# A change to a kernel

A Trainium2 kernel in Tile. Each change is traced through the code before it is run; then its result is given, and at the end why.

## The inputs

From the reference program:

~~~python
D_MODEL = 2048
BATCH = 1
SEQ = 256
DEPTH = 2
GRID_W = 64
HEAD_DIM = 128
MIX_WIDTH = D_MODEL
EPS = 1e-6
A_WIDTH = MIX_WIDTH // 2
A_GROUPS = 8
A_GROUP_DIM = A_WIDTH // A_GROUPS
CHUNK = 128
B_WIDTH = MIX_WIDTH - A_WIDTH
HYENA_ORDER = 2
HYENA_EMB = 33
HYENA_BANDS = (HYENA_EMB - 1) // 2
HYENA_FFN = 64
HYENA_TARGET = 1e-2
HYENA_FAST = 0.3
HYENA_SLOW = 1.5
AB_IN = 2 * A_WIDTH + (HYENA_ORDER + 1) * B_WIDTH
C_WIDTH = MIX_WIDTH // 2
C_HEADS = C_WIDTH // HEAD_DIM
NA_KH = 8
NA_KW = 16
D_WIDTH = MIX_WIDTH - C_WIDTH
D_HEADS = 8
D_HALF = D_WIDTH // (2 * D_HEADS)
Q_BLOCK = 128
ROPE_THETA = 10000.0
CD_IN = 3 * C_WIDTH + 3 * D_WIDTH
D_FF = 256 * ((8 * D_MODEL // 3 + 255) // 256)
N_EVEN = (DEPTH + 1) // 2
N_ODD = DEPTH // 2
kernel_name = 'hybrid_gmlp_hyena_natten_diffattn_encoder'
_first_inputs = setup_inputs
~~~

The reference program's inputs, by name, type and shape:

~~~text
x: float32 [1, 256, 2048]
norm_mix: float32 [2, 2048]
norm_ffn: float32 [2, 2048]
w_out: float32 [2, 2048, 2048]
ffn_up: float32 [2, 2048, 11264]
ffn_conv_w: float32 [2, 3, 11264]
ffn_conv_b: float32 [2, 11264]
ffn_down: float32 [2, 5632, 2048]
final_norm: float32 [2048]
ab_w_in: float32 [1, 2048, 5120]
a_vnorm: float32 [1, 1024]
a_ws: float32 [1, 8, 128, 128]
a_bs: float32 [1, 8, 128]
b_conv_w: float32 [1, 3, 3072]
b_conv_b: float32 [1, 3072]
b_filt_w1: float32 [1, 33, 64]
b_filt_b1: float32 [1, 64]
b_filt_w2: float32 [1, 64, 64]
b_filt_b2: float32 [1, 64]
b_filt_w3: float32 [1, 64, 4096]
b_filt_freq: float32 [1, 2, 64]
b_skip: float32 [1, 2, 1024]
cd_w_in: float32 [1, 2048, 6144]
c_rpb: float32 [1, 8, 15, 31]
d_lambda: float32 [1, 4, 64]
d_subln: float32 [1, 128]
~~~

## The kernel

This version passes the check below.

~~~python
import math
from collections import deque
from contextlib import ExitStack
import numpy as np
import concourse.bass as bass
import concourse.tile as tile
from concourse import mybir
from concourse.masks import make_identity
from concourse._compat import with_exitstack
F32 = mybir.dt.float32
BF16 = mybir.dt.bfloat16
F32R = mybir.dt.float32r
AF = mybir.ActivationFunctionType
ALU = mybir.AluOpType
AX = mybir.AxisListType
PSUM = bass.MemoryType.PSUM
P = 128
T = 256
NT = 2
D = 2048
NB = 512
KT = D // P
FF = 5632
EPS = 1e-6
AW = 1024
HALF = 512
MAGIC = 12582912.0
TWO_PI = 2.0 * math.pi
C1 = 6.28125
C2 = float(np.float32(TWO_PI - C1) - np.float32(0))
C2 = float((np.float32(C2).view(np.int32) & np.int32(-4096)).view(np.float32))
C3 = TWO_PI - C1 - C2
PI_LIM = 3.1415925
LAM_INIT = 0.8 - 0.6 * math.exp(-0.3 * 1)
FFN_HALVES = [(0, 6), (6, 11)]
OUT_PARTS = [(0, 12), (12, 4)]
N_RAW = 4
N_SPLIT = 4
CK = 2
LEAD_DMA = 6
LEAD_SPLIT = 2
LC_WAIT = 3
def bc(ap, pos, n):
    u = ap.unsqueeze(pos)
    shape = list(u.shape)
    shape[pos] = n
    return u.to_broadcast(shape)
@with_exitstack
def trunk(ctx: ExitStack, tc: tile.TileContext, A, out, dbg=None):
    nc = tc.nc
    ACT, DVE, PE, POOL = nc.scalar, nc.vector, nc.tensor, nc.gpsimd
    cp = ctx.enter_context(tc.tile_pool(name="cp", bufs=1))
    wp = ctx.enter_context(tc.tile_pool(name="wp", bufs=1))
    ep = ctx.enter_context(tc.tile_pool(name="ep", bufs=1))
    ps = ctx.enter_context(tc.tile_pool(name="ps", bufs=1, space=PSUM))
    uid = [0]
    def nm(s):
        uid[0] += 1
        return f"{s}{uid[0]}"
    def acc_tile():
        return ps.tile([P, NB], F32, tag="acc", name=nm("acc"), bufs=4)
    def tp_tile():
        return ps.tile([P, NB], F32, tag="tp", name=nm("tp"), bufs=4)
    def dump(key, ap):
        if dbg is not None and key in dbg:
            nc.gpsimd.dma_start(dbg[key], ap)
    chunks = []
    def plan(w, k0, nk, c0):
        for k in range(k0, k0 + nk, CK):
            chunks.append((w, k, c0))
    def plan_block(w, c0):
        plan(w, 0, KT, c0)
    w_in = [A["ab_w_in"], A["cd_w_in"]]
    IN0 = [AW, AW + NB, 0, NB]
    for h in range(2):
        IN0 += [2048 + s * 1024 + h * HALF for s in range(3)]
    IN1 = []
    for base in (0, 3072):
        for g in range(2):
            IN1 += [base + s * 1024 + g * NB for s in (2, 0, 1)]
    for layer, cols in enumerate((IN0, IN1)):
        for c0 in cols:
            plan_block(w_in[layer], c0)
        for k0, nk in OUT_PARTS:
            for n in range(4):
                plan(A["w_out"][layer], k0, nk, n * NB)
        for b0, b1 in FFN_HALVES:
            for b in range(b0, b1):
                plan_block(A["ffn_up"][layer], b * NB)
                plan_block(A["ffn_up"][layer], FF + b * NB)
            for n in range(4):
                plan(A["ffn_down"][layer], 4 * b0, 4 * (b1 - b0), n * NB)
    raws, splits = {}, {}
    st = {"dma": 0, "split": 0, "use": 0}
    def issue_dma(i):
        w, k, c0 = chunks[i]
        r = wp.tile([P, CK, NB], F32, tag="raw", name=nm("raw"), bufs=N_RAW)
        nc.sync.dma_start(
            r, w[k * P:(k + CK) * P, c0:c0 + NB].rearrange("(k p) c -> p k c", p=P))
        raws[i] = r
    def issue_split(i):
        r = raws.pop(i)
        wh = wp.tile([P, CK, NB], F32R, tag="wh", name=nm("wh"), bufs=N_SPLIT)
        wl = wp.tile([P, CK, NB], F32R, tag="wl", name=nm("wl"), bufs=N_SPLIT)
        ACT.copy(wh, r)
        DVE.tensor_tensor(wl, r, wh.bitcast(F32), ALU.subtract)
        splits[i] = (wh, wl)
    def feed(i):
        with tc.high_priority():
            while st["dma"] < min(len(chunks), i + LEAD_DMA):
                issue_dma(st["dma"])
                st["dma"] += 1
            while st["split"] < min(len(chunks), i + LEAD_SPLIT):
                issue_split(st["split"])
                st["split"] += 1
    soon, later = deque(), deque()
    BLOCKED = object()
    def step(q):
        for task in list(q):
            try:
                if next(task) is not BLOCKED:
                    return
            except StopIteration:
                q.remove(task)
                return
    def between():
        if soon:
            for _ in range(len(soon)):
                step(soon)
        elif later:
            step(later)
    def settle(upto=None):
        while soon:
            step(soon)
        while later and (upto is None or upto in later):
            step(later)
    def gemm(xs, w, k0, c0):
        accs = [acc_tile() for _ in range(NT)]
        n = len(xs)
        for j in range(0, n, CK):
            i = st["use"]
            st["use"] += 1
            feed(i)
            assert chunks[i][1:] == (k0 + j, c0), (chunks[i], k0, j, c0)
            wh, wl = splits.pop(i)
            for q in range(CK):
                xh, xl = xs[j + q]()
                for t in range(NT):
                    ts_ = slice(t * P, (t + 1) * P)
                    first, last = j + q == 0, j + q == n - 1
                    PE.matmul(accs[t], lhsT=xh[:, ts_], rhs=wh[:, q], start=first, stop=False)
                    PE.matmul(accs[t], lhsT=xh[:, ts_], rhs=wl[:, q], start=False, stop=False)
                    mm = PE.matmul(accs[t], lhsT=xl[:, ts_], rhs=wh[:, q], start=False, stop=last)
            with tc.issue_after(mm.ins):
                if j + CK < n:
                    between()
                elif later:
                    step(later)
        return accs
    class Parts:
        def __init__(self, h, l):
            self.h, self.l, self.done = h, l, set()
        def tile(self, k):
            def get():
                assert k in self.done, k
                return self.h[:, k], self.l[:, k]
            return get
        def tiles(self, n):
            return [self.tile(k) for k in range(n)]
        def wrote(self, k, n=1):
            self.done.update(range(k, k + n))
    def mm3(o, ah, al, bh, bl, start, stop):
        PE.matmul(o, lhsT=ah, rhs=bh, start=start, stop=False)
        PE.matmul(o, lhsT=ah, rhs=bl, start=False, stop=False)
        PE.matmul(o, lhsT=al, rhs=bh, start=False, stop=stop)
    def split_to(hi, lo, src):
        ACT.copy(hi, src)
        DVE.tensor_tensor(lo, src, hi.bitcast(F32), ALU.subtract)
    x_sb = cp.tile([P, NT, D], F32, tag="x", name="x_sb")
    def load_x(n):
        nc.sync.dma_start(
            x_sb[:, :, n * NB:(n + 1) * NB],
            A["x"][:, n * NB:(n + 1) * NB].rearrange("(t p) c -> p t c", p=P))
    gains = cp.tile([P, 4, KT], F32, tag="gains", name="gains")
    with tc.high_priority():
        nc.sync.dma_start(gains, A["gains"])
        for n in range(4):
            load_x(n)
            if n < 2:
                for _ in range(2):
                    issue_dma(st["dma"])
                    st["dma"] += 1
    ident = cp.tile([P, P], F32, tag="ident", name="ident")
    make_identity(nc, ident)
    nhalf = cp.tile([P, 16], F32, tag="nhalf", name="nhalf")
    POOL.memset(nhalf, -0.5)
    ones = cp.tile([P, 1], F32, tag="ones", name="ones")
    POOL.memset(ones, 1.0)
    hth = cp.tile([P, KT, T], F32R, tag="hth", name="hth")
    htl = cp.tile([P, KT, T], F32R, tag="htl", name="htl")
    def rsqrt_to(dst, ssq, n, width):
        m = ep.tile([P, width], F32, tag="rsq", name=nm("rsq"), bufs=2)
        DVE.tensor_scalar(m, ssq, 1.0 / n, EPS, op0=ALU.mult, op1=ALU.add)
        POOL.tensor_tensor(dst, m, nhalf[:, :width], ALU.pow)
    def e_tile():
        return ep.tile([P, NB], F32, tag="e", name=nm("e"), bufs=3)
    def junk_tile():
        return ep.tile([P, NB], BF16, tag="junk", name=nm("junk"), bufs=1)
    class Norm:
        def __init__(self, gi):
            self.gi = gi
            self.ss = ep.tile([P, NT, 4], F32, tag="ss", name=nm("ss"), bufs=2)
            self.h = Parts(hth, htl)
        def squares(self, n):
            for t in range(NT):
                ACT.activation(junk_tile(), x_sb[:, t, n * NB:(n + 1) * NB], AF.Square,
                               accum_out=self.ss[:, t, n:n + 1])
        def turn(self, n):
            for j in range(2):
                tp = tp_tile().rearrange("p (k t) -> p k t", k=2)
                for q in range(2):
                    kt = 4 * n + 2 * j + q
                    for t in range(NT):
                        PE.transpose(tp[:, q, t * P:(t + 1) * P],
                                     x_sb[:, t, kt * P:(kt + 1) * P], ident)
                for q in range(2):
                    kt = 4 * n + 2 * j + q
                    g = gains[:, self.gi, kt:kt + 1]
                    self.last = ACT.activation(hth[:, kt], tp[:, q], AF.Copy, scale=g)
                    DVE.scalar_tensor_tensor(htl[:, kt], tp[:, q], g, hth[:, kt].bitcast(F32),
                                             op0=ALU.mult, op1=ALU.subtract)
                    self.h.wrote(kt)
        def turn_soon(self, n):
            def run():
                self.turn(n)
                yield
            soon.append(run())
        def finish(self):
            s = ep.tile([P, NT], F32, tag="ssum", name=nm("ssum"), bufs=2)
            DVE.tensor_reduce(s, self.ss, AX.X, ALU.add)
            self.rs = ep.tile([P, NT], F32, tag="rs", name=nm("rs"), bufs=2)
            rsqrt_to(self.rs, s, D, NT)
    def add_residual(accs, n):
        for t in range(NT):
            xs = x_sb[:, t, n * NB:(n + 1) * NB]
            DVE.tensor_tensor(xs, accs[t], xs, ALU.add)
    def evac(accs, rs):
        es = []
        for t in range(NT):
            e = e_tile()
            ACT.activation(e, accs[t], AF.Copy, scale=rs[:, t:t + 1])
            es.append(e)
        return es
    def transposed(es):
        tps = []
        for j in range(2):
            tp = tp_tile().rearrange("p (k t) -> p k t", k=2)
            for q in range(2):
                f = 2 * j + q
                for t in range(NT):
                    PE.transpose(tp[:, q, t * P:(t + 1) * P], es[t][:, f * P:(f + 1) * P], ident)
            tps.append(tp)
        return tps
    def dwconv(es, cw, base, dst):
        tps = transposed(es)
        for f in range(4):
            tp = tps[f // 2][:, f % 2]
            w = cw[:, base + f]
            d = dst[:, f]
            ACT.activation(d, tp, AF.Identity, bias=w[:, 3:4], scale=w[:, 1:2])
            DVE.scalar_tensor_tensor(d[:, 1:T], tp[:, 0:T - 1], w[:, 0:1], d[:, 1:T],
                                     op0=ALU.mult, op1=ALU.add)
            DVE.scalar_tensor_tensor(d[:, 0:T - 1], tp[:, 1:T], w[:, 2:3], d[:, 0:T - 1],
                                     op0=ALU.mult, op1=ALU.add)
    def out_proj(layer, mix, waits, norm):
        for part, (k0, nk) in enumerate(OUT_PARTS):
            settle(waits[part])
            xs = [mix[k // 4].tile(k % 4) for k in range(k0, k0 + nk)]
            for n in range(4):
                accs = gemm(xs, A["w_out"][layer], k0, n * NB)
                add_residual(accs, n)
                if part == 1:
                    norm.squares(n)
                    norm.turn_soon(n)
    def ffn(layer, pre, norm, each):
        with tc.tile_pool(name=f"ffn{layer}", bufs=1) as fp:
            g = Parts(fp.tile([P, 24, T], F32R, tag="gth", name=nm("gth")),
                      fp.tile([P, 24, T], F32R, tag="gtl", name=nm("gtl")))
            cw = fp.tile([P, 2 * FF // P, 4], F32, tag="cw", name=nm("cw"))
            nc.gpsimd.dma_start(cw, A["ffn_conv"][layer])
            pair = []
            def glu(es, s, c0, k):
                d = fp.tile([P, 4, T], F32, tag=f"cv{s}", name=nm("cv"), bufs=2)
                dwconv(es, cw, c0 // P, d)
                pair.append(d)
                if s == 0:
                    ACT.activation(d, d, AF.Silu)
                else:
                    gt, vt = pair
                    pair.clear()
                    DVE.tensor_tensor(gt, gt, vt, ALU.mult)
                    split_to(g.h[:, k:k + 4], g.l[:, k:k + 4], gt)
                    g.wrote(k, 4)
                yield
            for part, (b0, b1) in enumerate(FFN_HALVES):
                g.done.clear()
                for b in range(b0, b1):
                    for s in range(2):
                        c0 = s * FF + b * NB
                        accs = gemm(pre.h.tiles(KT), A["ffn_up"][layer], 0, c0)
                        if part == 0 and b == 0 and s == 0:
                            pre.finish()
                        soon.append(glu(evac(accs, pre.rs), s, c0, 4 * (b - b0)))
                for n in range(4):
                    accs = gemm(g.tiles(4 * (b1 - b0)), A["ffn_down"][layer], 4 * b0, n * NB)
                    add_residual(accs, n)
                    if part == 1:
                        norm.squares(n)
                        each(n)
            settle()
    def layer0(pre, norm):
        with ExitStack() as es_:
            mp = es_.enter_context(tc.tile_pool(name="mix0", bufs=1))
            def mt(shape, tag, dt=F32, bufs=1):
                return mp.tile(shape, dt, tag=tag, name=nm(tag), bufs=bufs)
            def mix_tile(i):
                return Parts(mt([P, 4, T], f"mh{i}", F32R), mt([P, 4, T], f"ml{i}", F32R))
            mix = [mix_tile(i) for i in range(3)]
            w_in = A["ab_w_in"]
            fsm = mt([P, 4], "fsm")
            nc.scalar.dma_start(fsm, A["filt_small"])
            w1 = mt([33, 64], "w1")
            nc.scalar.dma_start(w1, A["b_filt_w1"])
            w2 = mt([64, P], "w2")
            nc.scalar.dma_start(w2, A["filt_w2"])
            zt = mt([33, T], "ko")
            nc.scalar.dma_start(zt, A["filt_z"])
            fh = mt([P, 4, P], "fh", F32R)
            fl = mt([P, 4, P], "fl", F32R)
            gh = mt([P, 4, T], "gh", F32R)
            gl = mt([P, 4, T], "gl", F32R)
            for tl, key in ((fh, "dft_f_hi"), (fl, "dft_f_lo"), (gh, "dft_g_hi"), (gl, "dft_g_lo")):
                nc.gpsimd.dma_start(tl, A[key])
            hcw = mt([P, 24, 4], "hcw")
            nc.gpsimd.dma_start(hcw, A["hy_conv"])
            skip = mt([P, 2, 8], "skip")
            nc.gpsimd.dma_start(skip, A["hy_skip"])
            avg = mt([P, AW], "w")
            nc.gpsimd.dma_start(avg, A["a_vnorm"].partition_broadcast(P))
            wst = mt([P, 8, P], "tm")
            nc.gpsimd.dma_start(wst, A["a_wst"])
            bst = mt([P, 8], "bst")
            nc.gpsimd.dma_start(bst, A["a_bst"])
            CQ = 256
            hs = mt([P, T], "hs")
            hd = mt([P, T], "hd")
            def filt_mlp():
                h = zt
                for i, w in enumerate((w1, w2)):
                    r = P if i else 64
                    pt = tp_tile()[:r, :T]
                    PE.matmul(pt, lhsT=w, rhs=h, start=True, stop=True)
                    a = mt([r, T], "uv")
                    DVE.tensor_scalar(a, pt, fsm[:r, i:i + 1], fsm[:r, 2 + i:3 + i],
                                      op0=ALU.add, op1=ALU.mult)
                    m = mt([r, T], "zh")
                    DVE.tensor_scalar(m, a, 1.0 / TWO_PI, MAGIC, op0=ALU.mult, op1=ALU.add)
                    DVE.tensor_scalar(m, m, MAGIC, None, op0=ALU.subtract)
                    for c in (C1, C2, C3):
                        DVE.scalar_tensor_tensor(a, m, -c, a, op0=ALU.mult, op1=ALU.add)
                    DVE.tensor_scalar(a, a, PI_LIM, -PI_LIM, op0=ALU.min, op1=ALU.max)
                    h = hs if i else mt([64, T], "zl")
                    ACT.activation(h, a, AF.Sin)
                    yield
                    yield
                DVE.memset(hs[64:, 0:1], 0.0)
                DVE.tensor_scalar(hd[:64], hs[:64], -1.0, None, op0=ALU.mult)
                DVE.tensor_copy(hd[64:], hs[64:])
            def forward(ah, al, per):
                pe, po = (tp_tile().rearrange("p (j c) -> p j c", j=2) for _ in range(2))
                for p, o in ((1, po), (0, pe)):
                    for r in range(2):
                        i = (p, r) if per else (p,)
                        mm3(o[:, r], fh[:, 2 * p + r], fl[:, 2 * p + r],
                            ah[(slice(None),) + i], al[(slice(None),) + i], True, True)
                return pe, po
            def butterfly(pe, po, dst):
                t = mt([P, 2, CQ], "ko")
                ACT.copy(t, po)
                DVE.tensor_tensor(dst[:, 0], pe, t, ALU.add)
                DVE.tensor_tensor(dst[:, 1], pe, t, ALU.subtract)
            def filt_unit(half, order, kq, rn):
                for pc in range(2):
                    c0 = half * HALF + pc * CQ
                    win = mt([P, 2, CQ], "uh")
                    nc.scalar.dma_start(win, A["decay"][:, :, c0:c0 + CQ])
                    w3 = mt([P, CQ], "ul")
                    nc.scalar.dma_start(w3, A["filt_w3"][:, order, c0:c0 + CQ])
                    sd = mt([P, 2, 2, CQ], "uv")
                    sdh = mt([P, 2, 2, CQ], "zh", F32R)
                    sdl = mt([P, 2, 2, CQ], "zl", F32R)
                    ha = mt([P, CQ], "ha")
                    has = []
                    for p in range(2):
                        pt = tp_tile().rearrange("p (j c) -> p j c", j=2)
                        for j, h in enumerate((hs, hd)):
                            PE.matmul(pt[:, j], lhsT=h[:, p * P:(p + 1) * P], rhs=w3,
                                      start=True, stop=True)
                        DVE.tensor_tensor(sd[:, p], pt, bc(win[:, p], 1, 2), ALU.mult)
                        split_to(sdh[:, p], sdl[:, p], sd[:, p])
                        ab = mt([P, 2, CQ], "ko")
                        ACT.activation(ab, sd[:, p], AF.Abs)
                        has.append(ab[:, 0] if p else ha)
                        DVE.tensor_tensor(has[p], ab[:, 0], ab[:, 1], ALU.max)
                    yield
                    yield
                    pn = tp_tile()
                    for q in range(2):
                        for p in range(2):
                            PE.matmul(pn[:, q:q + 1], lhsT=has[p][:, q * P:(q + 1) * P], rhs=ones,
                                      start=p == 0, stop=p == 1)
                    nrm = mt([P, 2], "nrm")
                    DVE.tensor_scalar(nrm, pn[:, :2], 256.0, None, op0=ALU.mult)
                    DVE.reciprocal(rn[:, 2 * pc:2 * pc + 2], nrm)
                    pe, po = forward(sdh, sdl, True)
                    butterfly(pe, po, kq[pc])
                    yield
            def long_conv(half, order, u, kq, rn, dst):
                def back(pc, wh, wl):
                    py = tp_tile().rearrange("p (q s) -> p q s", q=2)
                    for q in range(2):
                        cs = slice(q * P, (q + 1) * P)
                        for i, r in ((0, 0), (1, 0), (0, 1), (1, 1)):
                            mm3(py[:, q], wh[:, i, r, cs], wl[:, i, r, cs],
                                gh[:, 2 * i + r], gl[:, 2 * i + r], i + r == 0, i + r == 2)
                        f = 2 * pc + q
                        ACT.activation(dst[:, f], u[:, f], AF.Copy,
                                       scale=skip[:, order, 4 * half + f:4 * half + f + 1])
                        dv = dst[:, f].rearrange("p (s two) -> p two s", two=2)
                        DVE.scalar_tensor_tensor(dv, py[:, q].rearrange("p (two s) -> p two s", two=2), rn[:, f:f + 1], dv,
                                                 op0=ALU.mult, op1=ALU.add)
                for pc in range(2):
                    uh = mt([P, 2, CQ], "uh", F32R)
                    ul = mt([P, 2, CQ], "ul", F32R)
                    tu = tp_tile().rearrange("p (j c) -> p j c", j=2)
                    for q in range(2):
                        uv_ = u[:, 2 * pc + q].rearrange("p (s two) -> p two s", two=2)
                        for p in range(2):
                            PE.transpose(tu[:, p, q * P:(q + 1) * P], uv_[:, p], ident)
                    split_to(uh, ul, tu)
                    yield
                    pe, po = forward(uh, ul, False)
                    uv = mt([P, 2, 2, CQ], "uv")
                    butterfly(pe, po, uv)
                    k = kq[pc]
                    w = mt([P, 2, 2, CQ], "w")
                    tm = mt([P, 2, 2, CQ], "tm")
                    DVE.tensor_tensor(tm, k, uv, ALU.mult)
                    DVE.tensor_tensor(w[:, :, 0], tm[:, :, 0], tm[:, :, 1], ALU.add)
                    DVE.tensor_tensor(tm[:, :, 0], k[:, :, 0], uv[:, :, 1], ALU.mult)
                    DVE.tensor_tensor(tm[:, :, 1], k[:, :, 1], uv[:, :, 0], ALU.mult)
                    DVE.tensor_tensor(w[:, :, 1], tm[:, :, 0], tm[:, :, 1], ALU.subtract)
                    wh = mt([P, 2, 2, CQ], "zh", F32R)
                    wl = mt([P, 2, 2, CQ], "zl", F32R)
                    split_to(wh, wl, w)
                    for _ in range(LC_WAIT):
                        yield
                    back(pc, wh, wl)
                    yield
            def spatial(n, gu, gv):
                for j in range(2):
                    sp = tp_tile().rearrange("p (g t c) -> p g t c", g=2, t=2)
                    for q in range(2):
                        g = 2 * j + q
                        PE.matmul(sp[:, q], lhsT=wst[:, 4 * n + g],
                                  rhs=gv[:, :, g * P:(g + 1) * P], start=True, stop=True)
                        us = gu[:, :, g * P:(g + 1) * P]
                        DVE.scalar_tensor_tensor(us, sp[:, q], bst[:, 4 * n + g:4 * n + g + 1], us,
                                                 op0=ALU.add, op1=ALU.mult)
                yield
                yield
                for j, tp in enumerate(transposed([gu[:, t] for t in range(NT)])):
                    split_to(mix[n].h[:, 2 * j:2 * j + 2], mix[n].l[:, 2 * j:2 * j + 2], tp)
                mix[n].wrote(0, 4)
                yield
            later.append(filt_mlp())
            kqs, rns = {}, {}
            def filt(half, order, tags):
                kq = [mt([P, 2, 2, CQ], tg) for tg in tags]
                rn = mt([P, 4], f"rn{half}{order}")
                kqs[half, order], rns[half, order] = kq, rn
                yield from filt_unit(half, order, kq, rn)
            later.append(filt(0, 0, ("ka0", "ka1")))
            later.append(filt(0, 1, ("kb0", "kb1")))
            later.append(filt(1, 0, ("mh3", "ml3")))
            gvs = []
            ssv = mt([P, NT, 2], "ssv")
            for n in range(2):
                accs = gemm(pre.h.tiles(KT), w_in, 0, AW + n * NB)
                if n == 0:
                    pre.finish()
                gv = mt([P, NT, NB], ("cx0", "cx1")[n])
                for t in range(NT):
                    ACT.activation(gv[:, t], accs[t], AF.Gelu, scale=pre.rs[:, t:t + 1])
                    ACT.activation(junk_tile(), gv[:, t], AF.Square, accum_out=ssv[:, t, n:n + 1])
                gvs.append(gv)
            sv = mt([P, NT], "sv")
            DVE.tensor_reduce(sv, ssv, AX.X, ALU.add)
            rsv = mt([P, NT], "rsv")
            rsqrt_to(rsv, sv, AW, NT)
            for n in range(2):
                for t in range(NT):
                    DVE.scalar_tensor_tensor(gvs[n][:, t], gvs[n][:, t], rsv[:, t:t + 1],
                                             avg[:, n * NB:(n + 1) * NB],
                                             op0=ALU.mult, op1=ALU.mult)
            for n in range(2):
                accs = gemm(pre.h.tiles(KT), w_in, 0, n * NB)
                gu = mt([P, NT, NB], "cx2")
                for t in range(NT):
                    ACT.activation(gu[:, t], accs[t], AF.Gelu, scale=pre.rs[:, t:t + 1])
                later.appendleft(spatial(n, gu, gvs[n]))
            mix.append(None)
            def conv_task(es, s, half, cx):
                d = mt([P, 4, T], f"cx{s}")
                dwconv(es, hcw, s * 8 + half * 4, d)
                cx[("u", 0) if s == 0 else s] = d
                yield
            def filt_late(half, order, tags):
                while (0, 0) not in convolved:
                    yield BLOCKED
                yield from filt(half, order, tags)
            def order_task(half, order, cx):
                while ("u", order) not in cx:
                    yield BLOCKED
                u = cx["u", order]
                yield from long_conv(half, order, u, kqs[half, order], rns[half, order], u)
                convolved.add((half, order))
                while order + 1 not in cx:
                    yield BLOCKED
                d = cx[order + 1]
                DVE.tensor_tensor(d, d, u, ALU.mult)
                if order == 0:
                    cx["u", 1] = d
                else:
                    if half == 1:
                        mix[3] = mix_tile(3)
                    m = mix[2 + half]
                    split_to(m.h, m.l, d)
                    m.wrote(0, 4)
                yield
            cxs = [{}, {}]
            convolved = set()
            mark = order_task(0, 1, cxs[0])
            later.append(order_task(0, 0, cxs[0]))
            later.append(filt_late(1, 1, ("ka0", "ka1")))
            later.append(mark)
            later.append(order_task(1, 0, cxs[1]))
            later.append(order_task(1, 1, cxs[1]))
            for half in range(2):
                for s in range(3):
                    accs = gemm(pre.h.tiles(KT), w_in, 0, 2048 + s * 1024 + half * HALF)
                    soon.append(conv_task(evac(accs, pre.rs), s, half, cxs[half]))
            out_proj(0, mix, (mark, None), norm)
    def layer1(pre, norm):
        with ExitStack() as es_:
            mp = es_.enter_context(tc.tile_pool(name="mix1", bufs=1))
            def mt(shape, tag, dt=F32, bufs=1):
                return mp.tile(shape, dt, tag=tag, name=nm(tag), bufs=bufs)
            mix = [Parts(mt([P, 4, T], f"mh{i}", F32R), mt([P, 4, T], f"ml{i}", F32R))
                   for i in range(4)]
            w_in = A["cd_w_in"]
            rope = mt([P, NT, 2, 64], "rope")
            nc.gpsimd.dma_start(rope, A["rope"])
            sub = mt([P, 1], "sub")
            nc.gpsimd.dma_start(sub, A["d_subln"].rearrange("(p o) -> p o", o=1))
            subs = mt([P, 1], "subs")
            DVE.tensor_scalar(subs, sub, 1.0 - LAM_INIT, None, op0=ALU.mult)
            lp = mt([P, 2, 2, 64], "lp")
            nc.gpsimd.dma_start(lp, A["d_lambda"].partition_broadcast(P))
            lpr = mt([P, 2, 64], "lpr")
            DVE.tensor_tensor(lpr, lp[:, :, 0], lp[:, :, 1], ALU.mult)
            le = mt([P, 2], "le")
            DVE.tensor_reduce(le, lpr, AX.X, ALU.add)
            ACT.activation(le, le, AF.Exp)
            lam = mt([P, 1], "lam")
            DVE.tensor_tensor(lam, le[:, 0:1], le[:, 1:2], ALU.subtract)
            DVE.tensor_scalar(lam, lam, LAM_INIT, None, op0=ALU.add)
            def pv_split(src):
                tp = tp_tile().rearrange("p (k t) -> p k t", k=2)
                for kt in range(2):
                    for t in range(NT):
                        PE.transpose(tp[:, kt, t * P:(t + 1) * P],
                                     src[:, t, kt * P:(kt + 1) * P], ident)
                ph = mt([P, 2, T], "ph", F32R)
                pl = mt([P, 2, T], "pl", F32R)
                split_to(ph, pl, tp)
                return ph, pl
            def split_v(accs):
                vh = mt([P, NT, NB], "vh", F32R, 2)
                vl = mt([P, NT, NB], "vl", F32R, 2)
                for t in range(NT):
                    ACT.activation(vh[:, t], accs[t], AF.Copy, scale=pre.rs[:, t:t + 1])
                    DVE.scalar_tensor_tensor(vl[:, t], accs[t], pre.rs[:, t:t + 1],
                                             vh[:, t].bitcast(F32), op0=ALU.mult, op1=ALU.subtract)
                return vh, vl
            def turn_qk(es, name, dst, rotary):
                th = mt([P, 4, T], name + "h", F32R)
                tl = mt([P, 4, T], name + "l", F32R)
                if rotary:
                    rot = []
                    for t, e in enumerate(es):
                        ev = e.rearrange("p (m two d) -> p m two d", two=2, d=32)
                        a = mt([P, 8, 2, 32], "ra", F32, 2)
                        b = mt([P, 8, 2, 32], "rb")
                        cos = rope[:, t, 0].rearrange("p (two d) -> p two d", two=2)
                        sin = rope[:, t, 1].rearrange("p (two d) -> p two d", two=2)
                        DVE.tensor_tensor(a, ev, bc(cos, 1, 8), ALU.mult)
                        for i in range(2):
                            DVE.tensor_tensor(b[:, :, i], ev[:, :, 1 - i], bc(sin[:, i], 1, 8), ALU.mult)
                        DVE.tensor_tensor(a, a, b, ALU.add)
                        rot.append(a.rearrange("p m two d -> p (m two d)"))
                    es = rot
                dst[name] = None
                if rotary:
                    yield
                    yield
                for j, tp in enumerate(transposed(es)):
                    split_to(th[:, 2 * j:2 * j + 2], tl[:, 2 * j:2 * j + 2], tp)
                dst[name] = th, tl
                yield
            def load_bias(head):
                bias = mt([P, NT, 4, 64], "bias", F32, 2)
                for r in range(4):
                    nc.gpsimd.dma_start(bias[(r % 2) * 64:(r % 2) * 64 + 64, r // 2],
                                        A["rpb_band"][head, :, 3 - r:7 - r])
                return bias.rearrange("p t r c -> p t (r c)")
            sc_c = float(np.float32(128.0 ** -0.5))
            sc_d = float(np.float32(64.0 ** -0.5))
            def na_heads(g, dst):
                while dst.get("k") is None:
                    yield BLOCKED
                (qh, ql), (kh, kl), (vh, vl) = dst["q"], dst["k"], dst["v"]
                for hh in range(4):
                    bias = load_bias(4 * g + hh)
                    sc = tp_tile().rearrange("p (t k) -> p t k", t=2)
                    for t in range(NT):
                        ts_ = slice(t * P, (t + 1) * P)
                        mm3(sc[:, t], qh[:, hh, ts_], ql[:, hh, ts_], kh[:, hh], kl[:, hh], True, True)
                    s_sb = mt([P, NT, T], "s0", F32, 2)
                    DVE.scalar_tensor_tensor(s_sb, sc, sc_c, bias, op0=ALU.mult, op1=ALU.add)
                    nmx = mt([P, NT], "nmx", F32, 2)
                    DVE.tensor_reduce(nmx, s_sb, AX.X, ALU.max, negate=True)
                    sm = mt([P, NT], "sm", F32, 2)
                    for t in range(NT):
                        ACT.activation(s_sb[:, t], s_sb[:, t], AF.Exp, bias=nmx[:, t:t + 1],
                                       accum_out=sm[:, t:t + 1])
                    rc = mt([P, NT], "rc", F32, 2)
                    DVE.reciprocal(rc, sm)
                    for t in range(NT):
                        DVE.tensor_scalar(s_sb[:, t], s_sb[:, t], rc[:, t:t + 1], None, op0=ALU.mult)
                    yield
                    yield
                    ph, pl = pv_split(s_sb)
                    yield
                    ov = tp_tile()[:, :T]
                    for kt in range(2):
                        hs_ = slice(hh * P, (hh + 1) * P)
                        mm3(ov, vh[:, kt, hs_], vl[:, kt, hs_], ph[:, kt], pl[:, kt], kt == 0, kt == 1)
                    split_to(mix[g].h[:, hh], mix[g].l[:, hh], ov)
                    mix[g].wrote(hh)
                    yield
            def da_heads(g, dst):
                while dst.get("k") is None:
                    yield BLOCKED
                (qh, ql), (kh, kl), (vh, vl) = dst["q"], dst["k"], dst["v"]
                ob = mt([P, NT, 4, P], "ob")
                for hh in range(4):
                    es, rcs = [], []
                    for m in range(2):
                        rws = slice(64 * m, 64 * m + 64)
                        sc = tp_tile().rearrange("p (t k) -> p t k", t=2)
                        for t in range(NT):
                            ts_ = slice(t * P, (t + 1) * P)
                            mm3(sc[:, t], qh[rws, hh, ts_], ql[rws, hh, ts_],
                                kh[rws, hh], kl[rws, hh], True, True)
                        nmx = mt([P, NT], "nmx", F32, 2)
                        DVE.tensor_reduce(nmx, sc, AX.X, ALU.max, negate=True)
                        nms = mt([P, NT], "nms", F32, 2)
                        DVE.tensor_scalar(nms, nmx, sc_d, None, op0=ALU.mult)
                        sm = mt([P, NT], "sm", F32, 2)
                        e = mt([P, NT, T], f"s{m}", F32, 2)
                        for t in range(NT):
                            ACT.activation(e[:, t], sc[:, t], AF.Exp, bias=nms[:, t:t + 1], scale=sc_d,
                                           accum_out=sm[:, t:t + 1])
                        rc = mt([P, NT], f"rc{m}", F32, 2)
                        DVE.reciprocal(rc, sm)
                        es.append(e)
                        rcs.append(rc)
                    DVE.tensor_scalar(rcs[1], rcs[1], lam, None, op0=ALU.mult)
                    for t in range(NT):
                        DVE.tensor_scalar(es[1][:, t], es[1][:, t], rcs[1][:, t:t + 1], None, op0=ALU.mult)
                        DVE.scalar_tensor_tensor(es[0][:, t], es[0][:, t], rcs[0][:, t:t + 1], es[1][:, t],
                                                 op0=ALU.mult, op1=ALU.subtract)
                    yield
                    yield
                    ph, pl = pv_split(es[0])
                    yield
                    ov = tp_tile().rearrange("p (t q d) -> p t q d", t=2, q=2)[:, :, 0]
                    for t in range(NT):
                        ts_ = slice(t * P, (t + 1) * P)
                        for kt in range(2):
                            hs_ = slice(hh * P, (hh + 1) * P)
                            mm3(ov[:, t], ph[:, kt, ts_], pl[:, kt, ts_], vh[:, kt, hs_], vl[:, kt, hs_],
                                kt == 0, kt == 1)
                    ACT.copy(ob[:, :, hh], ov)
                    yield
                so = mt([P, NT, 4], "so")
                for t in range(NT):
                    for hh in range(4):
                        ACT.activation(junk_tile()[:, :P], ob[:, t, hh], AF.Square,
                                       accum_out=so[:, t, hh:hh + 1])
                ro = mt([P, NT, 4], "ro")
                rsqrt_to(ro.rearrange("p t h -> p (t h)"), so.rearrange("p t h -> p (t h)"), P, 8)
                for t in range(NT):
                    for hh in range(4):
                        DVE.tensor_scalar(ob[:, t, hh], ob[:, t, hh], ro[:, t, hh:hh + 1], None, op0=ALU.mult)
                yield
                yield
                m = mix[2 + g]
                for j, tp in enumerate(transposed([ob[:, t].rearrange("p h d -> p (h d)") for t in range(NT)])):
                    k = 2 * j
                    ACT.activation(m.h[:, k:k + 2], tp, AF.Copy, scale=subs)
                    DVE.scalar_tensor_tensor(m.l[:, k:k + 2], tp, subs, m.h[:, k:k + 2].bitcast(F32),
                                             op0=ALU.mult, op1=ALU.subtract)
                m.wrote(0, 4)
                yield
            marks = []
            for base, heads in ((0, na_heads), (3072, da_heads)):
                for g in range(2):
                    dst = {}
                    for s, name in ((2, "v"), (0, "q"), (1, "k")):
                        accs = gemm(pre.h.tiles(KT), w_in, 0, base + s * 1024 + g * NB)
                        if base == 0 and g == 0 and name == "v":
                            pre.finish()
                        if name == "v":
                            dst["v"] = split_v(accs)
                        else:
                            soon.append(turn_qk(evac(accs, pre.rs), name, dst, base > 0))
                    h = heads(g, dst)
                    later.append(h)
                    marks.append(h)
            out_proj(1, mix, (marks[2], None), norm)
    n0, n1, n2, n3, n4 = Norm(0), Norm(1), Norm(2), Norm(3), Norm(None)
    n0.turn(0)
    def start():
        for n in range(1, 4):
            n0.turn(n)
            yield
        with tc.issue_after(n0.last.ins):
            for n in range(4):
                n0.squares(n)
    soon.append(start())
    layer0(n0, n1)
    dump("x1", x_sb)
    ffn(0, n1, n2, n2.turn_soon)
    dump("x2", x_sb)
    layer1(n2, n3)
    dump("x3", x_sb)
    fin = ctx.enter_context(tc.tile_pool(name="fin", bufs=1))
    fg = fin.tile([P, D], F32, tag="fg", name="fg")
    nc.gpsimd.dma_start(fg, A["final_norm"].partition_broadcast(P))
    def gained(n):
        if n < 3:
            for t in range(NT):
                xs = x_sb[:, t, n * NB:(n + 1) * NB]
                DVE.tensor_tensor(xs, xs, fg[:, n * NB:(n + 1) * NB], ALU.mult)
    ffn(1, n3, n4, gained)
    n4.finish()
    rs = n4.rs
    for n in (3, 0, 1, 2):
        for t in range(NT):
            xs = x_sb[:, t, n * NB:(n + 1) * NB]
            if n == 3:
                DVE.scalar_tensor_tensor(xs, xs, rs[:, t:t + 1], fg[:, n * NB:(n + 1) * NB],
                                         op0=ALU.mult, op1=ALU.mult)
            elif t == 0:
                ACT.activation(xs, xs, AF.Copy, scale=rs[:, t:t + 1])
            else:
                DVE.tensor_scalar(xs, xs, rs[:, t:t + 1], None, op0=ALU.mult)
            q = nc.sync if t else nc.scalar
            q.dma_start(out[t * P:(t + 1) * P, n * NB:(n + 1) * NB], xs)
def _round12(a):
    b = a.astype(np.float32).view(np.uint32).astype(np.uint64)
    b = b + 0x7FF + ((b >> 12) & 1)
    return (b & 0xFFFFF000).astype(np.uint32).view(np.float32)
def _constants():
    f4 = np.float32
    c = {}
    f = np.arange(128) + 0.5
    s = np.arange(128)
    ff = np.empty((P, 4, P))
    gg = np.empty((P, 4, 2, P))
    for p in range(2):
        ang = np.pi * np.outer(2 * s + p, f) / 256.0
        for r, fn in enumerate((np.cos, np.sin)):
            ff[:, 2 * p + r] = fn(ang)
            gg[:, r, p] = fn(ang).T
            gg[:, 2 + r, p] = (1 - 2 * p) * fn(ang).T
    for key, m in (("dft_f", ff), ("dft_g", gg.reshape(P, 4, T))):
        hi = _round12(m.astype(f4))
        c[key + "_hi"] = hi
        c[key + "_lo"] = _round12((m - hi).astype(f4))
    order = np.concatenate([np.arange(0, T, 2), np.arange(1, T, 2)])
    t = (np.arange(T, dtype=f4) / f4(T - 1)).astype(f4)
    w = (f4(2.0 * math.pi) * np.arange(T, dtype=f4) / f4(T)).astype(f4)
    st = np.arange(15, dtype=f4) / f4(15)
    bands = np.append(f4(1e-4) * (f4(1) - st) + f4(15) * st, f4(15)).astype(f4)
    wb = (w[:, None] * bands[None]).astype(f4)
    z = np.concatenate([t[:, None], np.cos(wb), -np.sin(wb)], axis=1).astype(f4)
    c["filt_z"] = np.ascontiguousarray(z[order].T)
    mx, mn = math.log(1e-2) / 0.3, math.log(1e-2) / 1.5
    st = np.arange(1023, dtype=f4) / f4(1023)
    deltas = np.abs(np.append(f4(mn) * (f4(1) - st) + f4(mx) * st, f4(mx)).astype(f4))
    dec = np.exp(-t[:, None] * deltas).astype(f4)
    c["decay"] = np.ascontiguousarray(dec[order].reshape(2, P, 1024).transpose(1, 0, 2))
    inv = (f4(1) / (f4(10000.0) ** (np.arange(32, dtype=f4) * f4(2.0) / f4(64)))).astype(f4)
    ang = (np.arange(T, dtype=f4)[:, None] * inv[None]).astype(f4)
    co, si = np.cos(ang).astype(f4), np.sin(ang).astype(f4)
    rope = np.stack([np.concatenate([co, co], 1), np.concatenate([-si, si], 1)], 1)
    c["rope"] = np.ascontiguousarray(rope.reshape(2, P, 2, 64).transpose(1, 0, 2, 3))
    return c
def _arrays(inp):
    i = {k: np.asarray(v) for k, v in inp.items()}
    a = _constants()
    def col(v):
        return v.reshape(-1, P).T
    a["x"] = i["x"][0]
    a["gains"] = np.stack([col(i["norm_mix"][0]), col(i["norm_ffn"][0]),
                           col(i["norm_mix"][1]), col(i["norm_ffn"][1])], 1)
    a["w_out"] = i["w_out"]
    a["ffn_up"] = i["ffn_up"]
    a["ffn_down"] = i["ffn_down"]
    a["ab_w_in"] = i["ab_w_in"][0]
    a["cd_w_in"] = i["cd_w_in"][0]
    a["final_norm"] = i["final_norm"]
    def conv(w, b):
        return np.concatenate([w, b[None]], 0).reshape(4, -1, P).transpose(2, 1, 0)
    a["ffn_conv"] = np.stack([conv(i["ffn_conv_w"][l], i["ffn_conv_b"][l]) for l in range(2)])
    a["hy_conv"] = conv(i["b_conv_w"][0], i["b_conv_b"][0])
    a["hy_skip"] = i["b_skip"][0].reshape(2, 8, P).transpose(2, 0, 1)
    small = np.stack([i["b_filt_b1"][0], i["b_filt_b2"][0],
                      i["b_filt_freq"][0, 0], i["b_filt_freq"][0, 1]], 1)
    a["filt_small"] = np.concatenate([small, small], 0)
    a["b_filt_w1"] = i["b_filt_w1"][0]
    w2 = i["b_filt_w2"][0]
    a["filt_w2"] = np.concatenate([w2, w2], 1)
    a["filt_w3"] = i["b_filt_w3"][0].reshape(64, 2, 2, 1024).transpose(2, 0, 1, 3).reshape(P, 2, 1024)
    a["a_vnorm"] = i["a_vnorm"][0]
    a["a_wst"] = i["a_ws"][0].transpose(2, 0, 1)
    a["a_bst"] = i["a_bs"][0].T
    a["rpb_band"] = np.full((8, 64, 7, 64), -1e30, np.float32)
    for c in range(64):
        c0 = min(max(c - 8, 0), 64 - 16)
        a["rpb_band"][:, c, :, c0:c0 + 16] = i["c_rpb"][0][:, 4:11, c0 - c + 15:c0 - c + 31]
    a["d_lambda"] = i["d_lambda"][0].reshape(2, 2, 64)
    a["d_subln"] = i["d_subln"][0]
    return {k: np.ascontiguousarray(v) for k, v in a.items()}
def kernel(**inputs):
    import concourse.bacc as bacc
    from concourse.bass_utils import run_bass_kernel_spmd
    nc = bacc.Bacc("TRN2", target_bir_lowering=False, num_devices=1)
    host = _arrays(inputs)
    arrays, aps = {}, {}
    for k, v in host.items():
        arrays[f"in_{k}"] = v
        aps[k] = nc.dram_tensor(f"in_{k}", v.shape, mybir.dt.from_np(v.dtype), kind="ExternalInput").ap()
    o = nc.dram_tensor("out_0", (T, D), F32, kind="ExternalOutput").ap()
    with tile.TileContext(nc) as tc:
        trunk(tc, aps, o)
    r = run_bass_kernel_spmd(nc, [arrays], core_ids=[0])
    return r.results[0]["out_0"].reshape(1, T, D)
~~~

## The check

Each version is built for the chip and then run in the instruction-level simulator with its race detector on. The run must end, and the outputs must be finite and agree with the reference within bounds. A version can fail by a data race, a semaphore race, a deadlock, NaN or inf, wrong values, a read of memory that it has not written, or a refusal by the build. The simulator fills memory that was never written with NaN and refuses most reads of bytes that still belong to an earlier tile. Tile gives a tile its slot at its first write; tiles of one tag take their slots in the order in which the code first writes them, while other ready work may be reordered; a deadlock over slots is found when the kernel is built.

## Change 1, to the kernel above

~~~diff
--- before.py
+++ after.py
@@ -183,9 +183,10 @@
             A["x"][:, n * NB:(n + 1) * NB].rearrange("(t p) c -> p t c", p=P))
     gains = cp.tile([P, 4, KT], F32, tag="gains", name="gains")
     with tc.high_priority():
-        nc.sync.dma_start(gains, A["gains"])
         for n in range(4):
             load_x(n)
+            if n == 0:
+                nc.sync.dma_start(gains, A["gains"])
             if n < 2:
                 for _ in range(2):
                     issue_dma(st["dma"])
@@ -201,7 +202,7 @@
     def rsqrt_to(dst, ssq, n, width):
         m = ep.tile([P, width], F32, tag="rsq", name=nm("rsq"), bufs=2)
         DVE.tensor_scalar(m, ssq, 1.0 / n, EPS, op0=ALU.mult, op1=ALU.add)
-        POOL.tensor_tensor(dst, m, nhalf[:, :width], ALU.pow)
+        return POOL.tensor_tensor(dst, m, nhalf[:, :width], ALU.pow)
     def e_tile():
         return ep.tile([P, NB], F32, tag="e", name=nm("e"), bufs=3)
     def junk_tile():
@@ -239,7 +240,7 @@
             s = ep.tile([P, NT], F32, tag="ssum", name=nm("ssum"), bufs=2)
             DVE.tensor_reduce(s, self.ss, AX.X, ALU.add)
             self.rs = ep.tile([P, NT], F32, tag="rs", name=nm("rs"), bufs=2)
-            rsqrt_to(self.rs, s, D, NT)
+            return rsqrt_to(self.rs, s, D, NT)
     def add_residual(accs, n):
         for t in range(NT):
             xs = x_sb[:, t, n * NB:(n + 1) * NB]
@@ -328,29 +329,25 @@
             mix = [mix_tile(i) for i in range(3)]
             w_in = A["ab_w_in"]
             fsm = mt([P, 4], "fsm")
-            nc.scalar.dma_start(fsm, A["filt_small"])
             w1 = mt([33, 64], "w1")
-            nc.scalar.dma_start(w1, A["b_filt_w1"])
             w2 = mt([64, P], "w2")
-            nc.scalar.dma_start(w2, A["filt_w2"])
             zt = mt([33, T], "ko")
-            nc.scalar.dma_start(zt, A["filt_z"])
             fh = mt([P, 4, P], "fh", F32R)
             fl = mt([P, 4, P], "fl", F32R)
             gh = mt([P, 4, T], "gh", F32R)
             gl = mt([P, 4, T], "gl", F32R)
-            for tl, key in ((fh, "dft_f_hi"), (fl, "dft_f_lo"), (gh, "dft_g_hi"), (gl, "dft_g_lo")):
-                nc.gpsimd.dma_start(tl, A[key])
             hcw = mt([P, 24, 4], "hcw")
-            nc.gpsimd.dma_start(hcw, A["hy_conv"])
             skip = mt([P, 2, 8], "skip")
-            nc.gpsimd.dma_start(skip, A["hy_skip"])
             avg = mt([P, AW], "w")
-            nc.gpsimd.dma_start(avg, A["a_vnorm"].partition_broadcast(P))
             wst = mt([P, 8, P], "tm")
-            nc.gpsimd.dma_start(wst, A["a_wst"])
             bst = mt([P, 8], "bst")
-            nc.gpsimd.dma_start(bst, A["a_bst"])
+            def load_constants():
+                for tl, key in ((fsm, "filt_small"), (w1, "b_filt_w1"), (w2, "filt_w2"), (zt, "filt_z"),
+                                (fh, "dft_f_hi"), (fl, "dft_f_lo"), (wst, "a_wst"), (bst, "a_bst")):
+                    nc.gpsimd.dma_start(tl, A[key])
+                nc.gpsimd.dma_start(avg, A["a_vnorm"].partition_broadcast(P))
+                for tl, key in ((hcw, "hy_conv"), (skip, "hy_skip"), (gh, "dft_g_hi"), (gl, "dft_g_lo")):
+                    nc.gpsimd.dma_start(tl, A[key])
             CQ = 256
             hs = mt([P, T], "hs")
             hd = mt([P, T], "hd")
@@ -393,9 +390,9 @@
                 for pc in range(2):
                     c0 = half * HALF + pc * CQ
                     win = mt([P, 2, CQ], "uh")
-                    nc.scalar.dma_start(win, A["decay"][:, :, c0:c0 + CQ])
+                    nc.sync.dma_start(win, A["decay"][:, :, c0:c0 + CQ])
                     w3 = mt([P, CQ], "ul")
-                    nc.scalar.dma_start(w3, A["filt_w3"][:, order, c0:c0 + CQ])
+                    nc.sync.dma_start(w3, A["filt_w3"][:, order, c0:c0 + CQ])
                     sd = mt([P, 2, 2, CQ], "uv")
                     sdh = mt([P, 2, 2, CQ], "zh", F32R)
                     sdl = mt([P, 2, 2, CQ], "zl", F32R)
@@ -483,22 +480,23 @@
                     split_to(mix[n].h[:, 2 * j:2 * j + 2], mix[n].l[:, 2 * j:2 * j + 2], tp)
                 mix[n].wrote(0, 4)
                 yield
-            later.append(filt_mlp())
             kqs, rns = {}, {}
             def filt(half, order, tags):
                 kq = [mt([P, 2, 2, CQ], tg) for tg in tags]
                 rn = mt([P, 4], f"rn{half}{order}")
                 kqs[half, order], rns[half, order] = kq, rn
                 yield from filt_unit(half, order, kq, rn)
-            later.append(filt(0, 0, ("ka0", "ka1")))
-            later.append(filt(0, 1, ("kb0", "kb1")))
-            later.append(filt(1, 0, ("mh3", "ml3")))
             gvs = []
             ssv = mt([P, NT, 2], "ssv")
             for n in range(2):
                 accs = gemm(pre.h.tiles(KT), w_in, 0, AW + n * NB)
                 if n == 0:
-                    pre.finish()
+                    with tc.issue_after(pre.finish().ins):
+                        load_constants()
+                    later.append(filt_mlp())
+                    later.append(filt(0, 0, ("ka0", "ka1")))
+                    later.append(filt(0, 1, ("kb0", "kb1")))
+                    later.append(filt(1, 0, ("mh3", "ml3")))
                 gv = mt([P, NT, NB], ("cx0", "cx1")[n])
                 for t in range(NT):
                     ACT.activation(gv[:, t], accs[t], AF.Gelu, scale=pre.rs[:, t:t + 1])
~~~

### Trace

1. Diff in order.
 - `gains` DMA moves behind `load_x(0)` on the sync queue.
 - `rsqrt_to` and `Norm.finish` return the Pool instruction.
 - The layer-0 constant DMAs move into `load_constants`, all on gpsimd (tags fsm, w1, w2, ko, fh, fl, tm, bst, w, hcw, skip, gh, gl).
 - `win` and `w3` (tags uh, ul) move from scalar to sync.
 - `load_constants`, `filt_mlp` and three `filt` tasks start only after the first gemm, behind `pre.finish()`.

2. `gains`: is it read before it is written? `n0.turn(0)` stands far below the `with tc.high_priority()` block, so the dependence is recorded. Raw chunks issued early remain four, with `N_RAW = 4`. Nothing here changes the order of a tag.

3. Constants: who writes each tile before its first read? `zt`, `w1`, `w2` and `fsm` are read in `filt_mlp`, appended after `load_constants()`. `avg` is read after the second gemm. `wst` and `bst` are read in `spatial`. Between the `mt()` calls and the loads no other tile of ko, w or tm is written: during gemm a, `later` is empty and `soon` holds only `start()`. F32 into F32R stays on gpsimd, where a cast is allowed; the four moved from scalar are F32 to F32. The edge goes to a Pool instruction, and the pow needs only `ss`, which needs no constant. `win` and `w3` are plain F32 loads, legal on sync.

4. What the moved `later.append` lines change is the number of steps the background queue gets. A 16-tile gemm has 8 trips: 7 call `between()`, and the last runs `elif later: step(later)`.
 Gemm a before the change: `start()` takes 4 betweens (three yields, then squares and StopIteration), leaving 3+1 = 4 steps for `later`. After the change: `later` is empty throughout, so 0.

5. Work needed: `filt_mlp` has 4 yields, 5 steps. Each `filt` has 3 yields per pc, 6 yields, 7 steps. Total 5 + 21 = 26. `spatial` takes 4 steps and goes to the left end. `order_task` takes 10 steps in `long_conv` (per pc: 1 + `LC_WAIT` 3 + 1), step 11 for the multiply, step 12 to stop. A `conv_task` takes 2 betweens, leaving 6 `later` steps in that gemm.

6. Before the change: filter steps are a 4, b 8, c 8, d 4 (4 go to spatial 0), which makes 24. In e (half 0, s 0) there are 4 after spatial 1; filters end at 26, and the other 2 find everything BLOCKED, since `("u", 0)` arrives only in f.
 - f: order(0,0) steps 1–6. g: steps 7–12.
 - h: `filt_late` 1–6. i: `filt_late` 7, `mark` 1–5.
 - j: `mark` 6–11.
 Step 11 is the last to touch cx1 and cx2, so it is traced before `out_proj` settles.

7. After the change: b 8, c 8, d 4, e 4 give 24 of 26.
 - f: the last 2 filter steps, then order(0,0) 1–4. g: 5–10.
 - h: 11, 12, then `filt_late` 1–4.
 - i: `filt_late` 5–7, `mark` 1–3.
 - j: `mark` 4–9.
 So `mark` enters `out_proj` two steps short: step 10 (`back` of pc 1) and step 11 (`DVE.tensor_tensor(d, d, u, ALU.mult)`) are not yet traced.

8. Does that matter for cx0? `conv_task` of half 1, s 0 runs first in i; order(0,0) step 11, the last reader of the old cx0, was traced in h. That one is harmless.

9. cx1: `conv_task` of half 1, s 1 runs at the start of j, with `mark` at step 3. Its `transposed(es)` fills two tp tiles, and then `ACT.activation(d, tp, ...)` is the first write of the new cx1 tile (bufs=1). The old cx1 is `mark`'s `u`, read and rewritten by `back` and last read in step 11. The write must wait, and both tp tiles stay occupied. Can `mark` steps 4–9 proceed with the other two of four tp slots? Step 5 needs one `py`, step 6 one `tu`, step 7 two (`pe`, `po`), each freed by its own consumers. They fit.

10. cx2: after j, `soon` receives `conv_task` of half 1, s 2. `out_proj` calls `settle(waits[0])`, that is `settle(mark)`, whose first loop is `while soon: step(soon)`. So this conv is traced before `mark` step 10. Its `transposed(es)` takes two more tp tiles; its first write of cx2 must wait for the old cx2, which is `cx[2]` of half 0, read in `mark` step 11 by the multiply and by `split_to(m.h, m.l, d)`.

11. Then `mark` step 10 asks for `py = tp_tile()`, later in the code than the two conv pairs. tp has `bufs=4`: two held by conv s 1 (waiting on cx1, hence on steps 10 and 11), two by conv s 2 (waiting on cx2, hence on step 11). Step 11 needs `dst` completed by step 10's `py`. The cycle is closed: py → tp slot → conv's ACT read → cx1/cx2 slot → `mark` step 11 → py.

12. Could reordering escape it? Tiles of one tag are first written in code order, so `py` cannot overtake the conv tp tiles. The `e` tiles give no relief, since the transposes complete and free them. Without the change, step 11 precedes the second conv in the code and py already has its slot, so only two tp tiles are held.

13. Could another step reach `mark` earlier? `step` takes the first unblocked task: order(0,0), then `filt_late`, then `mark`; none gives way. The 2 idle steps in e absorbed half of the lost four; the other two are exactly the ones missing.

14. Weighing: the operands are legal, and the moved loads are ordered before their readers. The slot cycle over tp, cx1 and cx2 holds on every schedule and precedes any execution. The forecast is a deadlock found when the kernel is built.

Verdict before the run: it deadlocks (chance of passing: 4 in 100).

### Result

The version deadlocked.

~~~text
DeadlockException: Deadlock detected!
Tile cx1508_2392 (needed by I-2403, InstActivation from kernel.py::271) is waiting for a slot of tag 'cx1' of pool 'mix0' (bufs=1); all of that tag's slots are held by cx1358_1629.
Tile cx2546_2613 (needed by I-2624, InstActivation from kernel.py::271) is waiting for a slot of tag 'cx2' of pool 'mix0' (bufs=1); all of that tag's slots are held by cx2402_1899.
Tile tp549_2636 (needed by I-2637, InstMatmult from kernel.py::173) is waiting for a slot of tag 'tp' of pool 'ps' (bufs=4); all of that tag's slots are held by tp509_2393, tp510_2398, tp547_2614, tp548_2619.
Tile wh612_3011 (needed by I-3013, InstTensorCopy from kernel.py::105) is waiting for a slot of tag 'wh' of pool 'wp' (bufs=4); all of that tag's slots are held by wh573_2765, wh576_2783, wh605_2945, wh609_2992.
Tile raw611_3009 (needed by I-3010, InstDMACopy from kernel.py::98) is waiting for a slot of tag 'raw' of pool 'wp' (bufs=4); all of that tag's slots are held by raw598_2907, raw601_2925, raw604_2943, raw608_2990.
If the tiles on a line above must be live at the same time, raise bufs= for their tag or give some of them another tag.
  line 876, in kernel: with tile.TileContext(nc) as tc:
~~~

## Trying a fix

Step 11 found it: tp549_2636 is `py` of `mark`; tp509_2393 and tp510_2398 await cx1508_2392, tp547_2614 and tp548_2619 await cx2546_2613. `cx1358_1629` and `cx2402_1899` end in `mark` step 11. That step must be traced before the last `conv_task`.

~~~diff
--- before.py
+++ after.py
@@ -558,4 +558,6 @@
                 for s in range(3):
                     accs = gemm(pre.h.tiles(KT), w_in, 0, 2048 + s * 1024 + half * HALF)
+                    if half == 1 and s == 2:
+                        settle(mark)
                     soon.append(conv_task(evac(accs, pre.rs), s, half, cxs[half]))
             out_proj(0, mix, (mark, None), norm)
~~~

After the last input gemm `soon` is empty and `mark` stands at step 9, so `settle(mark)` traces steps 10 to 12. Only two tp tiles are then held by a waiting conv, and `py` takes another slot; step 11 frees cx1 and cx2 before the last conv. No tile or space is added. The remaining risk is a second fault in the moved loads, or in the later filter steps, hidden behind the build's deadlock. Chance of passing: 89 in 100.

The patched version passed the check.

The run confirms that tracing steps 10 to 12 of `mark` before the last `conv_task` lets the build and the check pass; the patched version was not run on a chip. In it the conv that waits on cx1 still stands before those steps, so that wait alone, with two of the four `tp` slots, does not close the cycle. The try's "That step must be traced before the last `conv_task`" is stricter than the code requires: step 10 takes the last `tp` tile of `mark`, and step 11 takes none, so tracing step 10 first should be enough. That was not run. The patch cures the fault and keeps the whole change. It gives up the freedom of that conv's code, and of the `evac` before it, to precede those steps. Stepping only `later` up to `mark` between the conv loop and `out_proj` is another place, not run; `settle(mark)` there would not do, since it empties `soon`, and so traces the last conv, first.

## Why change 1 failed

The deciding rule, stated with the check, is that tiles of one tag are first written in code order, so `py` cannot pass convs that hold `tp` slots while they wait for tiles that `mark` still uses. In the passing kernel the four steps taken during the first gemm, with two idle ones to spare, put step 11 ahead of the last conv. The stalled `wh` and `raw` lines are probably a backlog.

On a chip. The build stops while the instructions are being ordered, so no program exists and nothing reaches a chip.

The trace in hindsight. The forecast was right. Step 7 decided it: "`mark` enters `out_proj` two steps short". The recount agrees: 26 filter steps, 24 done by the end of e, `mark` at 3 after i and 9 after j.

Step 3 has one false phrase, harmless here: "the pow needs only `ss`". The instruction also reads `nhalf[:, :width]`, a tile set by an earlier Pool memset.

The message bears out steps 9 to 12 with the two cx waits and the four tp holders. That the tile still waiting for a tp slot is `py` is read from the code: the message names a matmul at line 173, and `py` in `back` is the next `tp_tile()` after the s=2 conv. The patched version supplies the two missing steps before that conv, and it passed.

To carry over. When a change delays tasks fed by a stepped work queue, recount how many steps each task has taken when the next writer of a tag whose slots it still holds is traced, and whether that writer already holds slots the task still needs.
